# A change to a kernel

A Trainium2 kernel in Tile for eight cores. Each change is traced through the code before it is run; then its result is given, and at the end why.

## The inputs

From the reference program:

~~~python
D_MODEL = 1024
BATCH = 1
SEQ = 256
DEPTH = 2
N_META = 16
D_FF = 2816
REC_WIDTH = 512
REC_BLOCKS = 8
REC_BLOCK_DIM = REC_WIDTH // REC_BLOCKS
CONV_WIDTH = 4
LRU_C = 8.0
N_Q_HEADS = 8
N_KV_HEADS = 2
Q_PER_KV = N_Q_HEADS // N_KV_HEADS
HEAD_DIM = 64
ATTN_WIDTH = N_Q_HEADS * HEAD_DIM
KV_WIDTH = N_KV_HEADS * HEAD_DIM
WINDOW = 128
BLOCK = 128
ROPE_DIM = HEAD_DIM // 4
ROPE_THETA = 500000.0
D_IN = 2 * REC_WIDTH + ATTN_WIDTH + 2 * KV_WIDTH
D_MIX = REC_WIDTH + ATTN_WIDTH
DEEPNORM_ALPHA = (2.0 * DEPTH) ** 0.25
DEEPNORM_BETA = (8.0 * DEPTH) ** -0.25
LN_EPS = 1e-5
RMS_EPS = 1e-6
NEG_INF = -1e30
kernel_name = "hybrid_rglru_swa_sink_macaron_deepnorm"
~~~

The reference program's inputs, by name, type and shape, before any split over the cores:

~~~text
x: bfloat16 [1, 256, 1024]
meta_tokens: bfloat16 [16, 1024]
ffn1_w_gate: bfloat16 [2, 1024, 2816]
ffn1_w_up: bfloat16 [2, 1024, 2816]
ffn1_w_down: bfloat16 [2, 2816, 1024]
ln1_g: bfloat16 [2, 1024]
ln1_b: bfloat16 [2, 1024]
w_in: bfloat16 [2, 1024, 1792]
conv_w: bfloat16 [2, 4, 512]
conv_b: bfloat16 [2, 512]
gate_a_w: bfloat16 [2, 8, 64, 64]
gate_a_b: bfloat16 [2, 512]
gate_x_w: bfloat16 [2, 8, 64, 64]
gate_x_b: bfloat16 [2, 512]
lru_lambda: bfloat16 [2, 512]
attn_sinks: bfloat16 [2, 8]
norm_rec_g: bfloat16 [2, 512]
norm_attn_g: bfloat16 [2, 512]
w_out: bfloat16 [2, 1024, 1024]
ln2_g: bfloat16 [2, 1024]
ln2_b: bfloat16 [2, 1024]
ffn2_w_gate: bfloat16 [2, 1024, 2816]
ffn2_w_up: bfloat16 [2, 1024, 2816]
ffn2_w_down: bfloat16 [2, 2816, 1024]
ln3_g: bfloat16 [2, 1024]
ln3_b: bfloat16 [2, 1024]
~~~

## The kernel

This version passes the check below.

~~~python
import contextlib
import numpy as np
import concourse.tile as tile
from concourse import mybir, bass, masks
BF = mybir.dt.bfloat16
F32 = mybir.dt.float32
I32 = mybir.dt.int32
ACTF = mybir.ActivationFunctionType
ALU = mybir.AluOpType
AX = mybir.AxisListType
G8 = [list(range(8))]
ALPHA = float((2.0 * 2) ** 0.25)
T = 17
N = 136
Q = 68
MAGIC = float(0x5F3759DF)
MESH = ("core_a", "core_b", "hbm")
def input_shard_spec():
    s = {}
    for f in ("ffn1", "ffn2"):
        s[f + "_w_gate"] = (None, None, MESH)
        s[f + "_w_up"] = (None, None, MESH)
        s[f + "_w_down"] = (None, MESH, None)
    s["conv_w"] = (None, None, MESH)
    for n in ("conv_b", "gate_a_b", "gate_x_b", "lru_lambda", "attn_sinks"):
        s[n] = (None, MESH)
    s["gate_a_w"] = (None, MESH, None, None)
    s["gate_x_w"] = (None, MESH, None, None)
    return s
def _tables():
    pos = np.arange(272, dtype=np.float32)
    inv = np.float32(500000.0) ** (-np.arange(0, 16, 2, dtype=np.float32) / np.float32(16))
    ang = pos[None, :] * inv.astype(np.float32)[:, None]
    c = np.ones((128, 272), np.float32)
    s = np.zeros((128, 272), np.float32)
    for base in (0, 64):
        for j in range(16):
            c[base + j] = np.cos(ang[j % 8])
            s[base + j] = np.sin(ang[j % 8])
    c[:64] *= 0.125
    s[:64] *= 0.125
    return c, s
def _mask():
    q = np.arange(272)[:, None]
    k = np.arange(272)[None, :]
    ok = (k <= q) & ((k < 16) | (q - k < 128))
    m = np.where(ok, 0.0, -1e30).astype(np.float32)
    return np.ascontiguousarray(m.reshape(4, Q, 272).transpose(1, 0, 2))
def kernel(tc, ins, outs):
    nc = tc.nc
    es = contextlib.ExitStack()
    with es:
        K(tc, ins, outs, es).build()
COST = {"V": (0.07, 1.05e-3), "A": (0.06, 0.85e-3), "G": (0.1, 2.2e-3), "P": (0.0, 0.5e-3)}
class InOrder:
    def __init__(self, k, key, eng):
        self._k, self._key, self._eng = k, key, eng
    def __getattr__(self, name):
        fn = getattr(self._eng, name)
        def call(*a, **kw):
            r = fn(*a, **kw)
            if not isinstance(r, bass.BassInstruction):
                return r
            self._k.charge(self._key, a[0] if a else kw["out"])
            return self._k.tc.keep_in_program_order(r)
        return call
class K:
    def __init__(self, tc, ins, outs, es):
        self.tc, self.nc, self.ins, self.outs, self.es = tc, tc.nc, ins, outs, es
        nc = self.nc
        self.free, self.now, self.late = dict.fromkeys(COST, 0.0), 0.0, 0.0
        self.V, self.A, self.G, self.P = (InOrder(self, k, e) for k, e in
                                          zip("VAGP", (nc.vector, nc.scalar, nc.gpsimd, nc.tensor)))
        P = lambda n, b: es.enter_context(tc.sbuf_pool(name=n, bufs=b))
        self.cp = P("const", 1)
        self.wp = P("wts", 1)
        self.xp = P("xch", 1)
        self.wk = P("work", 1)
        self.pp = [es.enter_context(tc.psum_pool(name=f"ps{hf}", bufs=4)) for hf in range(2)]
    def charge(self, key, out):
        n = 1
        for d in out.shape[1:]:
            n *= d
        c0, c1 = COST[key]
        start = max(self.now, self.free[key])
        self.late = max(self.late, start - self.now)
        self.free[key] = start + c0 + c1 * n
    def mm(self, *a, **k):
        return self.P.matmul(*a, **k)
    def pin(self, ins):
        return self.tc.keep_in_program_order(ins)
    def spin(self, n):
        ps = self.ps(0, [128, N])
        for _ in range(n):
            self.mm(ps[:], self.ident[:], self.zero[:], start=True, stop=True)
    def pump(self, n, anchor=None):
        while n > 0 and self.pend and self.pend[0][0] not in self.held:
            n -= 1
            ins = self.pend.pop(0)[1]()
            if anchor is not None:
                self.tc.add_manual_dep(ins.ins, anchor.ins.name,
                                       mybir.DependencyInfo(mybir.DependencyClass.Sync, mybir.DependencyReason.DATA),
                                       reason="weights wait their window")
    def need(self, tag):
        for n in range(len(self.pend), 0, -1):
            if self.pend[n - 1][0] == tag:
                return self.pump(n)
    def tr(self, *a, **k):
        return self.P.transpose(*a, **k)
    def ps(self, hf, shape, dt=F32):
        return self.pp[hf].tile(shape, dt, name=f"ps{hf}")
    def setup(self):
        nc, ins, cp, wp = self.nc, self.ins, self.cp, self.wp
        self.zero = cp.tile([128, N], BF, name="zero")
        nc.vector.memset(self.zero[:], 0.0)
        self.ident = cp.tile([128, 128], BF, name="ident")
        masks.make_identity(nc, self.ident[:])
        xt = cp.tile([Q, 4, 1024], BF, name="xt")
        x = ins["x"][0]
        a_, q = nc.scalar, nc.sync
        a_.dma_start(out=xt[0:16, 0, :], in_=ins["meta_tokens"][:, :])
        a_.dma_start(out=xt[16:Q, 0, :], in_=x[0:52, :])
        q.dma_start(out=xt[:, 1, :], in_=x[52:52 + Q, :])
        a_.dma_start(out=xt[:, 2, :], in_=x[52 + Q:52 + 2 * Q, :])
        a_.dma_start(out=xt[:, 3, :], in_=x[52 + 2 * Q:256, :])
        self.xt = xt
        self.w = {}
        for l in range(2):
            for f in ("ffn1", "ffn2"):
                if (l, f) == (1, "ffn2"):
                    self.w[l, f] = self.w[0, "ffn1"]
                    continue
                wg = wp.tile([128, 8, 384], BF, name=f"{f}g{l}")
                wu = wp.tile([128, 8, 384], BF, name=f"{f}u{l}")
                wd = wp.tile([128, 3, 1024], BF, name=f"{f}d{l}")
                nc.vector.memset(wg[:, :, 352:384], 0.0)
                nc.vector.memset(wu[:, :, 352:384], 0.0)
                nc.vector.memset(wd[96:128, 2, :], 0.0)
                self.w[l, f] = (wg, wu, wd)
        self.pend, self.held = [], {(1, "wo"), (1, "ffn2")}
        self.load_ffn(0, "ffn1")
        self.pump(4)
        pt = cp.tile([128, 128], BF, name="pt")
        nc.vector.memset(pt[:], 0.0)
        p_ = nc.gpsimd
        self.lam = cp.tile([64, 2], BF, name="lam")
        with nc.allow_non_contiguous_dma(reason="128 words"):
            p_.dma_start(out=self.lam[:], in_=ins["lru_lambda"][:, :].rearrange("l p -> p l"))
        gw = cp.tile([64, 2, 128], BF, name="gw")
        p_.dma_start(out=gw[:, :, 0:64], in_=ins["gate_a_w"][:, :, :, :].rearrange("l h i j -> i (l h) j"))
        p_.dma_start(out=gw[:, :, 64:128], in_=ins["gate_x_w"][:, :, :, :].rearrange("l h i j -> i (l h) j"))
        p_.dma_start(out=pt[118:126, 0:64], in_=ins["conv_w"][:, :, :].rearrange("l k c -> (l k) c"))
        p_.dma_start(out=pt[114:116, 0:64], in_=ins["conv_b"][:, :])
        p_.dma_start(out=pt[114:116, 64:128], in_=ins["conv_b"][:, :])
        p_.dma_start(out=pt[112:114, 0:64], in_=ins["gate_a_b"][:, :])
        p_.dma_start(out=pt[112:114, 64:128], in_=ins["gate_x_b"][:, :])
        self.pt, self.gw = pt, gw
        pid = nc.sync.partition_id()
        kvh = pid // 4
        self.pump(3)
        self.sink = cp.tile([Q, 2], BF, name="sink")
        c_np, s_np = _tables()
        self.ctab = cp.tile([128, 272], F32, name="ctab")
        self.stab = cp.tile([128, 272], F32, name="stab")
        self.mask = cp.tile([Q, 4, 272], BF, name="mask")
        ct, st = nc.inline_tensor(c_np, name="ctab_c"), nc.inline_tensor(s_np, name="stab_c")
        mk = nc.inline_tensor(_mask().astype(mybir.dt.np(BF)), name="mask_c")
        for i, n in enumerate(("ln1_g", "ln1_b", "ln2_g", "ln2_b", "ln3_g", "ln3_b")):
            q.dma_start(out=pt[16 * i:16 * i + 16, :], in_=ins[n][:, :].rearrange("l (t p) -> (l t) p", p=128))
        q.dma_start(out=pt[96:112, 0:64], in_=ins["norm_rec_g"][:, :].rearrange("l (t p) -> (l t) p", p=64))
        q.dma_start(out=pt[96:112, 64:128], in_=ins["norm_attn_g"][:, :].rearrange("l (t p) -> (l t) p", p=64))
        D = lambda o, i, tag: self.pend.append((tag, lambda: q.dma_start(out=o, in_=i)))
        wo = wp.tile([128, 8, 1024], BF, name="wo")
        self.wv = {}
        for l in range(2):
            if l == 1:
                self.load_ffn(0, "ffn2")
                self.load_ffn(1, "ffn1")
            win = wp.tile([128, 8, 384], BF, name=f"win{l}")
            wv = self.wv[l] = wp.tile([128, 8, 64], BF, name=f"wv{l}")
            nc.vector.memset(win[:, :, 256:384], 0.0)
            src = ins["w_in"][l].rearrange("(k p) c -> p k c", p=128)
            D(win[:, :, 128:192], src[:, :, bass.ds(pid * 64 + 1024, 64)], (l, "win"))
            D(win[:, :, 192:256], src[:, :, bass.ds(kvh * 64 + 1536, 64)], (l, "win"))
            D(wv[:], src[:, :, bass.ds(kvh * 64 + 1664, 64)], (l, "win"))
            D(win[:, :, 0:64], src[:, :, bass.ds(pid * 64, 64)], (l, "win"))
            D(win[:, :, 64:128], src[:, :, bass.ds(pid * 64 + 512, 64)], (l, "win"))
            if l == 0:
                D(self.ctab[:], ct[:, :], (l, "win"))
                D(self.stab[:], st[:, :], (l, "win"))
                D(self.mask[:], mk[:, :, :], (l, "win"))
                for i in range(2):
                    D(self.sink[:, i:i + 1], ins["attn_sinks"][i:i + 1, :].broadcast_to([Q, 1]), (l, "win"))
            for h in range(2):
                for r in range(0, 8, 2):
                    D(wo[64 * h:64 * h + 64, r:r + 2, :],
                      ins["w_out"][l, 512 * h + 64 * r:512 * h + 64 * r + 128, :].rearrange("(r p) d -> p r d", p=64), (l, "wo"))
            self.w[l, "win"], self.w[l, "wo"] = win, wo
        self.load_ffn(1, "ffn2")
        self.pump(11)
    def prep_win(self, l):
        win, wv, e = self.w[l, "win"], self.wv[l], self.G
        for o, i in ((256, 128), (320, 192)):
            e.tensor_scalar(win[:, :, o:o + 8], win[:, :, i + 8:i + 16], -1.0, None, ALU.mult)
            e.tensor_copy(win[:, :, o + 8:o + 16], win[:, :, i:i + 8])
        e.tensor_copy(win[:, :, 288:320], wv[:, :, 0:32])
        e.tensor_copy(win[:, :, 352:384], wv[:, :, 32:64])
    def load_ffn(self, l, f):
        nc, ins = self.nc, self.ins
        wg, wu, wd = self.w[l, f]
        g = ins[f + "_w_gate"][l].rearrange("(k p) c -> p k c", p=128)
        u = ins[f + "_w_up"][l].rearrange("(k p) c -> p k c", p=128)
        D = lambda o, i: self.pend.append(((l, f), lambda: nc.sync.dma_start(out=o, in_=i)))
        for k in (0, 4):
            D(wg[:, k:k + 4, 0:352], g[:, k:k + 4, :])
            D(wu[:, k:k + 4, 0:352], u[:, k:k + 4, :])
        d = ins[f + "_w_down"][l]
        D(wd[:, 0, :], d[0:128, :])
        D(wd[:, 1, :], d[128:256, :])
        D(wd[0:96, 2, :], d[256:352, :])
    def setup1(self):
        nc, cp = self.nc, self.cp
        self.ones = cp.tile([128, 128], BF, name="ones")
        nc.vector.memset(self.ones[:], 1.0 / 1024)
        self.blk = cp.tile([128, 128], BF, name="blk")
        nc.vector.memset(self.blk[:], 0.0)
        nc.vector.memset(self.blk[0:64, 0:64], 1.0 / 512)
        nc.vector.memset(self.blk[64:128, 64:128], 1.0 / 512)
        self.cw = cp.tile([64, 2, 4, 2, 128], BF, name="cw")
        nc.vector.memset(self.cw[:], 0.0)
        self.xr = [cp.tile([64, 3 + 272], BF, name=f"xr{l}") for l in range(2)]
        self.kb = [cp.tile([64, 272], BF, name=f"kb{l}") for l in range(2)]
        self.vp = [cp.tile([Q, 4, 128], BF, name=f"vp{l}") for l in range(2)]
        for l in range(2):
            nc.vector.memset(self.xr[l][:, 0:3], 0.0)
            nc.vector.memset(self.vp[l][:, :, 0:64], 0.0)
    def setup2(self):
        nc, cp, V, A = self.nc, self.cp, self.V, self.A
        pp = self.ps(0, [128, 128], BF)
        self.tr(pp[:], self.pt[:], self.ident[:])
        p32 = self.p32 = cp.tile([128, 128], F32, name="p32")
        V.tensor_copy(p32[:], pp[:])
        pg = self.pg = cp.tile([128, 128], F32, name="pg")
        V.tensor_scalar(pg[:], p32[:], 0.375, None, ALU.mult)
        cbb = cp.tile([64, 2], BF, name="cbb")
        V.tensor_copy(cbb[:], p32[0:64, 114:116])
        self.gbias = cp.tile([128, 2], F32, name="gbias")
        pb = self.ps(0, [128, 2])
        for l in range(2):
            self.mm(pb[:, l:l + 1], self.gw[:, l, :], cbb[:, l:l + 1], start=True, stop=True)
        V.tensor_add(self.gbias[:], pb[:], p32[:, 112:114])
        V.tensor_scalar(self.gbias[:], self.gbias[:], 0.5, None, ALU.mult)
    def setup3(self):
        nc, cp, V, A = self.nc, self.cp, self.V, self.A
        sp = cp.tile([64, 2], F32, name="sp")
        t1 = cp.tile([64, 2], F32, name="sp1")
        A.activation(sp[:], self.lam[:], ACTF.Relu, scale=-1.0)
        A.activation(t1[:], self.lam[:], ACTF.Abs)
        A.activation(t1[:], t1[:], ACTF.Exp, scale=-1.0)
        A.activation(t1[:], t1[:], ACTF.Ln, bias=1.0)
        self.warm(ACTF.Exp)
        self.c8 = cp.tile([64, 2], F32, name="c8")
        self.nc8 = cp.tile([64, 2], F32, name="nc8")
        self.G.tensor_add(sp[:], sp[:], t1[:])
        self.G.tensor_scalar(self.c8[:], sp[:], -4.0, None, ALU.mult)
        self.G.tensor_scalar(self.nc8[:], sp[:], 4.0, None, ALU.mult)
    def prep_mix(self, l):
        for k in range(4):
            sc = self.p32[0:64, 118 + 4 * l + k:119 + 4 * l + k]
            self.V.tensor_scalar(self.cw[:, l, k, 0, :], self.gw[:, l, :], sc, None, ALU.mult)
            self.V.tensor_scalar(self.cw[:, l, k, 1, 64:128], self.ident[0:64, 0:64], sc, None, ALU.mult)
    def load_h0(self):
        nc = self.nc
        pid = nc.vector.partition_id()
        self.h, self.ah = [None, None], [None, None]
        for hf in range(2):
            h0 = self.hbufs[(0, "mix"), hf]
            for j in range(2):
                i = 2 * hf + j
                pt = self.ps(hf, [128, 8, Q], BF)
                for d in range(8):
                    self.tr(pt[:, d, :], self.xt[:, i, 128 * d:128 * d + 128], self.ident[0:Q, 0:Q])
                o = h0[:, 4 * j:4 * j + 4, :, :].rearrange("p r d t -> p d r t")
                s = pt[:].rearrange("p d (r t) -> p d r t", t=T)
                self.V.tensor_copy(o, s)
            ah = self.wk.tile([128, 8, T], F32, name=f"ah{hf}")
            self.V.tensor_copy(ah[:], h0[:, bass.ds(pid, 1), :, :].rearrange("p r d t -> p (r d) t"))
            self.h[hf], self.ah[hf] = h0, ah[:]
    def rsqrt(self, v, tag, shape):
        V = self.V
        tl = lambda n, dt=F32: self.wk.tile(shape, dt, name=f"{n}{tag}")
        yi, t, w, r, yn = tl("nwi", I32), tl("nwt"), tl("nww"), tl("nwr"), tl("nwy")
        V.tensor_scalar(yi[:], v.bitcast(I32), -0.5, MAGIC, ALU.mult, ALU.add)
        y = yi[:].bitcast(F32)
        yield 0.2
        V.tensor_tensor(t[:], y, y, ALU.mult)
        yield 0.2
        V.tensor_tensor(w[:], t[:], v, ALU.mult)
        yield 0.2
        V.scalar_tensor_tensor(r[:], w[:], -10.0 / 3.0, w[:], ALU.add, ALU.mult)
        yield 0.2
        V.scalar_tensor_tensor(yn[:], r[:], 5.0, y, ALU.add, ALU.mult)
        yield 0.2
        return yn[:]
    def ln(self, pr, gi, l, hf):
        wk, V, A, G = self.wk, self.V, self.A, self.G
        z = wk.tile([128, 8, T], F32, name=f"z{hf}")
        zz = wk.tile([128, 8, 2, T], BF, name=f"zz{hf}")
        V.scalar_tensor_tensor(z[:], self.ah[hf], ALPHA, pr, ALU.mult, ALU.add)
        yield 0.3
        A.activation(zz[:, :, 1, :], z[:], ACTF.Square)
        V.tensor_copy(zz[:, :, 0, :], z[:])
        yield 0.3
        st = self.ps(hf, [128, 2, T])
        for d in range(8):
            self.mm(st[:], self.ones[:], zz[:, d, :, :], start=(d == 0), stop=(d == 7))
        yield 0.4
        mc = wk.tile([128, T], F32, name=f"mc{hf}")
        m2 = wk.tile([128, T], F32, name=f"m2{hf}")
        v = wk.tile([128, T], F32, name=f"v{hf}")
        b3 = lambda a: a.unsqueeze(1).broadcast_to([128, 8, T])
        col = lambda tl, i: tl[:, 16 * i + 8 * l:16 * i + 8 * l + 8].unsqueeze(2).broadcast_to([128, 8, T])
        zg = wk.tile([128, 8, T], F32, name=f"zg{hf}")
        V.tensor_copy(mc[:], st[:, 0, :])
        yield 0.2
        G.tensor_tensor(zg[:], z[:], b3(mc[:]), ALU.subtract)
        G.tensor_tensor(zg[:], zg[:], col(self.pg, gi), ALU.mult)
        V.scalar_tensor_tensor(m2[:], mc[:], -1.0, mc[:], ALU.mult, ALU.mult)
        yield 0.2
        V.scalar_tensor_tensor(v[:], st[:, 1, :], 1e-5, m2[:], ALU.add, ALU.add)
        yield 0.2
        y = yield from self.rsqrt(v[:], f"{hf}", [128, T])
        hg = wk.tile([128, 8, T], F32, name=f"hg{hf}")
        V.tensor_tensor(hg[:], zg[:], b3(y), ALU.mult)
        yield 0.3
        hb = self.hbt[hf][:, 0:N].rearrange("p (d t) -> p d t", t=T)
        V.tensor_tensor(hb, hg[:], col(self.p32, gi + 1), ALU.add)
        ah = wk.tile([128, 8, T], F32, name=f"ah{hf}")
        self.later[hf] = lambda: G.tensor_tensor(ah[:], hg[:], col(self.p32, gi + 1), ALU.add)
        self.ah[hf] = ah[:]
        return hb
    def gather_h(self, hf, tag):
        cc = self.cc
        h = self.hbufs[tag, hf]
        sem = self.sem()
        inc = cc.remote_dma_broadcast_einops(h[:].rearrange("p r d t -> p r (d t)"), self.hbt[hf][:, 0:N],
                                             remote_sem=sem, repeat="R p f -> S p R f")
        cc.wait_inc(sem, inc, acquire=[h[:]])
        self.later[hf]()
        self.h[hf] = h
    def silu(self, ps, act, m, hf):
        sg = self.wk.tile([128, N], F32, name=f"sg{hf}{m}")
        self.A.activation(sg[:], ps[:, 0, :], ACTF.Tanh, scale=0.5)
        self.V.scalar_tensor_tensor(sg[:], sg[:], 1.0, ps[:, 0, :], ALU.add, ALU.mult)
        self.V.scalar_tensor_tensor(act[:, m, :], sg[:], 0.25, ps[:, 1, :], ALU.mult, ALU.mult)
    def ffn_first(self, l, f):
        wg, wu, wd = self.w[l, f]
        ps = {}
        for hf in range(2):
            for m in range(3):
                ps[hf, m] = self.ps(hf, [128, 2, N])
        self.act = [self.wk.tile([128, 3, N], BF, name=f"act{hf}") for hf in range(2)]
        for d0 in (0, 4):
            for hf in range(2):
                for m in range(3):
                    for j, w_ in enumerate((wg, wu)):
                        for d in range(d0, d0 + 4):
                            self.mm(ps[hf, m][:, j, :], w_[:, d, 128 * m:128 * m + 128], self.h[hf][:, :, d, :],
                                    start=(d == 0 and j == 0), stop=(d == 7), skip_group_check=True)
                    if d0 == 4:
                        self.silu(ps[hf, m], self.act[hf], m, hf)
    def ffn_gu(self, l, f, hf):
        if hf == 0:
            self.need((l, f))
            self.start = self.clock[0]
            yield 0.0
        else:
            yield max(0.0, self.start + 5.0 - self.clock[1])
        wg, wu, wd = self.w[l, f]
        h = self.h[hf]
        act = self.act[hf] = self.wk.tile([128, 3, N], BF, name=f"act{hf}")
        for m in range(3):
            ps = self.ps(hf, [128, 2, N])
            for w_, j in ((wg, 0), (wu, 1)):
                for d in range(8):
                    ins = self.mm(ps[:, j, :], w_[:, d, 128 * m:128 * m + 128], h[:, :, d, :], start=(d == 0), stop=(d == 7))
            self.pump(1, ins)
            yield 0.5
            self.silu(ps, act, m, hf)
            yield 0.6
    def ffn_down(self, l, f, hf):
        wk, cc = self.wk, self.cc
        wd = self.w[l, f][2]
        act = self.act[hf]
        src = wk.tile([128, 8, 8, T], BF, name=f"src{hf}")
        grp = ((0, 3), (3, 3), (6, 2))
        pds = [self.ps(hf, [128, n, N]) for _, n in grp]
        for k in range(3):
            for (d0, n), pd in zip(grp, pds):
                for j in range(n):
                    c = 128 * (d0 + j)
                    self.mm(pd[:, j, :], wd[:, k, c:c + 128], act[:, k, :], start=(k == 0 and j == 0), stop=(k == 2),
                            skip_group_check=True)
        yield 1.5
        for i, ((d0, n), pd) in enumerate(zip(grp, pds)):
            o = src[:, :, d0:d0 + n, :].rearrange("p s d t -> p d s t")
            i_ = pd[:].rearrange("p d (s t) -> p d s t", t=T)
            if i == 0:
                self.V.tensor_copy(o, i_)
            else:
                self.A.activation(o, i_, ACTF.Copy)
        if f == "ffn1" and hf == 0:
            self.prep_mix(l)
        yield 0.4
        rb = self.rbufs[l, f, hf]
        sem = self.sem()
        inc = cc.remote_dma_broadcast_einops(rb[:], src[:].rearrange("p s d t -> p s (d t)"), remote_sem=sem,
                                             rearrange="R p S f -> S p R f")
        cc.wait_inc(sem, inc, acquire=[rb[:]])
        yield 1.9
    def ffn_b(self, l, f, hf):
        rb = self.rbufs[l, f, hf]
        pr = self.ps(hf, [128, N])
        for r in range(8):
            ins = self.mm(pr[:], self.ident[:], rb[:, r, :], start=(r == 0), stop=(r == 7))
        self.pump(2 - hf, ins)
        yield 0.6
        hb = yield from self.ln(pr[:].rearrange("p (d t) -> p d t", t=T), 0 if f == "ffn1" else 4, l, hf)
        if (l, f) == (1, "ffn2"):
            yield 0.3
            self.finish(hb, hf)
        else:
            self.gather_h(hf, (l, f))
            yield 1.8
    def finish(self, hb, hf):
        wk, cc, nc = self.wk, self.cc, self.nc
        pt = self.ps(hf, [128, 2, 128])
        for d in range(8):
            g, j = d // 2, d % 2
            self.mm(pt[32 * g:32 * g + 32, j, :], self.hbt[hf][:, T * d:T * d + 32], self.ident[:],
                    start=True, stop=True, tile_position=(0, 32 * g), skip_group_check=True)
        ot = wk.tile([128, 256], BF, name=f"ot{hf}")
        self.V.tensor_copy(ot[:], pt[:].rearrange("p j q -> p (j q)"))
        ob = self.obufs[hf]
        sem = self.sem()
        inc = cc.remote_dma_broadcast_einops(ob[:], ot[:], remote_sem=sem, repeat="R p f -> S p R f")
        cc.wait_inc(sem, inc, acquire=[ob[:]])
        out = self.outs[0][0]
        o4 = ob[:].rearrange("(g p) r c -> g p r c", p=32)
        if hf == 0:
            for g in range(4):
                c = slice(256 * g, 256 * g + 256)
                nc.sync.dma_start(out=out[1:120, c].rearrange("(r t) d -> t r d", t=T), in_=ob[32 * g:32 * g + T, 1:8, :])
            nc.sync.dma_start(out=out[0, :].rearrange("(g c) -> g c", g=4), in_=o4[:, 16, 0, :])
        else:
            for g in range(4):
                c = slice(256 * g, 256 * g + 256)
                e = nc.sync if g % 2 == 0 else nc.scalar
                e.dma_start(out=out[120:256, c].rearrange("(r t) d -> t r d", t=T), in_=ob[32 * g:32 * g + T, :, :])
    def mixer(self, l, hf):
        wk, cc, V, A, G = self.wk, self.cc, self.V, self.A, self.G
        h, win, wo = self.h[hf], self.w[l, "win"], self.w[l, "wo"]
        xr, kb, vp = self.xr[l], self.kb[l], self.vp[l]
        c0, nk, nkt = N * hf, N * (hf + 1), 2 * (hf + 1)
        f32 = lambda n, p=128: wk.tile([p, N], F32, name=f"{n}{hf}")
        def proj(m, ps):
            for d in range(8):
                ins = self.mm(ps[:], win[:, d, 128 * m:128 * m + 128], h[:, :, d, :], start=(d == 0), stop=(d == 7))
            self.pump(1, ins)
            return ps
        p1 = proj(1, self.ps(hf, [128, N]))
        yield 0.6
        qc, qs, vt = f32("qc"), f32("qs"), wk.tile([128, N], BF, name=f"vt{hf}")
        V.tensor_tensor(qc[:], p1[:], self.ctab[:, c0:c0 + N], ALU.mult)
        p2 = proj(2, self.ps(hf, [128, N]))
        yield 0.6
        A.activation(vt[:], p2[:], ACTF.Copy)
        V.tensor_tensor(qs[:], p2[:], self.stab[:, c0:c0 + N], ALU.mult)
        p0 = proj(0, self.ps(hf, [128, N]))
        yield 0.2
        qb = wk.tile([64, N], BF, name=f"qb{hf}")
        V.tensor_tensor(qb[:], qc[0:64, :], qs[0:64, :], ALU.add)
        V.tensor_tensor(kb[:, c0:c0 + N], qc[64:128, :], qs[64:128, :], ALU.add)
        yield 0.4
        A.activation(xr[:, 3 + c0:3 + c0 + N], p0[0:64, :], ACTF.Copy)
        g2 = f32("g2")
        gs = f32("gs")
        A.activation(gs[64:128, :], p0[64:128, :], ACTF.Copy)
        A.activation(g2[64:128, :], p0[64:128, :], ACTF.Square, scale=float(np.sqrt(0.044715)))
        scs = []
        for j in range(2):
            sc = self.ps(hf, [Q, 273])
            self.mm(sc[:, 0:nk], qb[:, Q * j:Q * j + Q], kb[:, 0:nk], start=True, stop=False, skip_group_check=True)
            self.mm(sc[:, 0:nk], self.ident[0:Q, 0:Q], self.mask[:, 2 * hf + j, 0:nk], start=False, stop=True, skip_group_check=True)
            self.mm(sc[:, nk:nk + 1], self.ident[0:Q, 0:Q], self.sink[:, l:l + 1], start=False, stop=True, skip_group_check=True)
            scs.append(sc)
        yield 0.3
        gx = self.ps(hf, [128, 2, N])
        for i in range(2):
            for k in range(4):
                ins = self.mm(gx[:, i, :], self.cw[:, l, k, i, :], xr[:, c0 + k:c0 + k + N], start=(k == 0), stop=(k == 3))
        self.pump(1, ins)
        nm = [wk.tile([Q, 1], F32, name=f"nm{hf}{j}") for j in range(2)]
        sm = [wk.tile([Q, 1], F32, name=f"sm{hf}{j}") for j in range(2)]
        pe = [wk.tile([Q, 273], F32, name=f"pe{j}") for j in range(2)]
        pn = wk.tile([Q, 2, 272], BF, name=f"pn{hf}")
        V.tensor_reduce(nm[0][:], scs[0][:, 0:nk + 1], AX.X, ALU.max, negate=True)
        yield 0.3
        V.tensor_reduce(nm[1][:], scs[1][:, 0:nk + 1], AX.X, ALU.max, negate=True)
        A.activation(pe[0][:, 0:nk + 1], scs[0][:, 0:nk + 1], ACTF.Exp, bias=nm[0][:], accum_out=sm[0][:])
        pv = self.ps(hf, [Q, 2, 128], BF)
        for j in range(2):
            self.tr(pv[:, j, :], vt[:, Q * j:Q * j + Q], self.ident[:])
        yield 0.2
        th, a, ty = f32("th"), f32("a", 64), f32("ty", 64)
        c8, nc8 = self.c8[:, l:l + 1], self.nc8[:, l:l + 1]
        A.activation(th[:], gx[:, 0, :], ACTF.Tanh, scale=0.5, bias=self.gbias[:, l:l + 1])
        V.scalar_tensor_tensor(g2[64:128, :], g2[64:128, :], 1.0, gs[64:128, :], ALU.add, ALU.mult)
        yield 0.3
        A.activation(pe[1][:, 0:nk + 1], scs[1][:, 0:nk + 1], ACTF.Exp, bias=nm[1][:], accum_out=sm[1][:])
        V.reciprocal(sm[0][:], sm[0][:])
        V.tensor_scalar(pn[:, 0, 0:nk], pe[0][:, 0:nk], sm[0][:], None, ALU.mult)
        yield 0.3
        A.activation(a[:], th[0:64, :], ACTF.Exp, scale=c8, bias=c8)
        V.reciprocal(sm[1][:], sm[1][:])
        V.tensor_scalar(pn[:, 1, 0:nk], pe[1][:, 0:nk], sm[1][:], None, ALU.mult)
        yield 0.3
        A.activation(ty[:], th[0:64, :], ACTF.Tanh, scale=nc8, bias=nc8)
        a2 = f32("a2", 64)
        G.tensor_tensor(a2[:], a[:], a[:], ALU.mult)
        for x in range(2):
            A.activation(vp[:, 2 * hf:2 * hf + 2, 64 + 32 * x:96 + 32 * x], pv[:, :, 64 * x + 32:64 * x + 64], ACTF.Copy)
        yield 0.3
        xc = f32("xc")
        A.activation(xc[64:128, :], gx[64:128, 1, :], ACTF.Identity, bias=self.p32[64:128, 114 + l:115 + l])
        u, ix, iu = f32("u", 64), f32("ix", 64), f32("iu", 64)
        V.scalar_tensor_tensor(u[:], a2[:], 1.0, ty[:], ALU.add, ALU.mult)
        yield 0.1
        V.scalar_tensor_tensor(ix[:], th[64:128, :], 1.0, xc[64:128, :], ALU.add, ALU.mult)
        G.tensor_tensor(iu[:], ix[:], u[:], ALU.mult)
        A.activation(g2[64:128, :], g2[64:128, :], ACTF.Tanh, scale=float(np.sqrt(2 / np.pi)))
        pT = self.ps(hf, [Q, 4, N], BF)
        for kt in range(nkt):
            for j in range(2):
                ins = self.tr(pT[:, kt, Q * j:Q * j + Q], pn[:, j, Q * kt:Q * kt + Q], self.ident[0:Q, 0:Q])
        self.pump(1, ins)
        yield 0.2
        pTs = wk.tile([Q, 4, N], BF, name=f"pTs{hf}")
        V.tensor_copy(pTs[:, 0:nkt, :], pT[:, 0:nkt, :])
        po = self.ps(hf, [128, N])
        for kt in range(nkt):
            self.mm(po[:], vp[:, kt, :], pTs[:, kt, :], start=(kt == 0), stop=(kt == nkt - 1))
        y = wk.tile([128, N], BF, name=f"y{hf}")
        A.activation(y[64:128, :], po[64:128, :], ACTF.Copy)
        yield 0.1
        rs = yield from self.rsqrt(u[:], f"u{hf}", [64, N])
        ge, hs = f32("ge", 64), f32("hs", 64)
        V.scalar_tensor_tensor(ge[:], g2[64:128, :], 1.0, gs[64:128, :], ALU.add, ALU.mult)
        yield 0.2
        V.scalar_tensor_tensor(iu[:], iu[:], 0.5 * 0.375, rs, ALU.mult, ALU.mult)
        yield 0.3
        V.tensor_tensor_scan(hs[:], a[:], iu[:], 0.0 if hf == 0 else self.hlast[l], ALU.mult, ALU.add)
        self.hlast[l] = hs[:, N - 1:N]
        yield 0.4
        V.scalar_tensor_tensor(y[0:64, :], hs[:], 0.5, ge[:], ALU.mult, ALU.mult)
        yield 0.3
        yb = self.ybufs[l, hf]
        sem = self.sem()
        inc = cc.remote_dma_broadcast_einops(yb[:], y[:].rearrange("p (s t) -> p s t", t=T), remote_sem=sem,
                                             rearrange="R p S f -> S p R f")
        cc.wait_inc(sem, inc, acquire=[yb[:]])
        yield 1.1
        sq = wk.tile([128, 8, T], BF, name=f"sq{hf}")
        V.tensor_tensor(sq[:], yb[:], yb[:], ALU.mult)
        yg = wk.tile([128, 8, T], F32, name=f"yg{hf}")
        G.tensor_tensor(yg[:], yb[:], self.pg[:, 96 + 8 * l:104 + 8 * l].unsqueeze(2).broadcast_to([128, 8, T]), ALU.mult)
        yield 0.3
        ps = self.ps(hf, [128, T])
        for r in range(8):
            ins = self.mm(ps[:], self.blk[:], sq[:, r, :], start=(r == 0), stop=(r == 7))
        self.need((l, "wo"))
        self.pump(1, ins)
        yield 0.4
        v = wk.tile([128, T], F32, name=f"v{hf}")
        V.tensor_scalar(v[:], ps[:], 1e-6, None, ALU.add)
        yield 0.2
        r_ = yield from self.rsqrt(v[:], f"{hf}", [128, T])
        yn = wk.tile([128, 8, T], BF, name=f"yn{hf}")
        V.tensor_tensor(yn[:], yg[:], r_.unsqueeze(1).broadcast_to([128, 8, T]), ALU.mult)
        yield 0.3
        pm = self.ps(hf, [128, 8, T])
        for d in range(8):
            for r in range(8):
                ins = self.mm(pm[:, d, :], wo[:, r, 128 * d:128 * d + 128], yn[:, r, :], start=(r == 0), stop=(r == 7))
        if hf == 1:
            self.held.clear()
        self.pump(1, ins)
        yield 2.0
        yield from self.ln(pm[:], 2, l, hf)
        self.gather_h(hf, (l, "mix"))
        yield 1.8
    def half(self, hf):
        for l in range(2):
            if l:
                yield from self.ffn_gu(l, "ffn1", hf)
            yield from self.ffn_down(l, "ffn1", hf)
            if hf == 0:
                self.need((l, "win"))
                self.prep_win(l)
            yield from self.ffn_b(l, "ffn1", hf)
            yield from self.mixer(l, hf)
            yield from self.ffn_gu(l, "ffn2", hf)
            yield from self.ffn_down(l, "ffn2", hf)
            yield from self.ffn_b(l, "ffn2", hf)
    def warm(self, f):
        d = self.wk.tile([128, 1], F32, name="warm")
        self.A.activation(d[:], self.ident[:, 0:1], f)
    def sem(self):
        s = self.sems[0]
        self.sems = self.sems[1:]
        return s
    def build(self):
        tc, nc = self.tc, self.nc
        self.setup()
        xp = self.xp
        self.hbufs, self.rbufs, self.ybufs, self.obufs = {}, {}, {}, {}
        for hf in range(2):
            for f in ("ffn1", "ffn2"):
                self.rbufs[0, f, hf] = self.rbufs[1, f, hf] = xp.tile([128, 8, N], BF, name=f"rb{f}{hf}")
            for f in ("ffn1", "mix", "ffn2"):
                self.hbufs[(0, f), hf] = self.hbufs[(1, f), hf] = xp.tile([128, 8, 8, T], BF, name=f"hb{f}{hf}")
            for l in range(2):
                self.ybufs[l, hf] = xp.tile([128, 8, T], BF, name=f"yb{l}{hf}")
            self.obufs[hf] = xp.tile([128, 8, 256], BF, name=f"ob{hf}")
        shared = []
        for d in (self.hbufs, self.rbufs, self.ybufs, self.obufs):
            for t in d.values():
                if all(t is not u for u in shared):
                    shared.append(t)
        shared = [t[:] for t in shared]
        self.hlast, self.later = {}, [None, None]
        self.hbt = [self.cp.tile([128, 160], BF, name=f"hbt{hf}") for hf in range(2)]
        for hf in range(2):
            nc.vector.memset(self.hbt[hf][:, N:160], 0.0)
        with tc.collective(replica_groups=G8, shared_outs=shared, sems=24) as cc:
            self.cc = cc
            self.sems = list(cc.sems)
            self.setup1()
            self.spin(24)
            self.load_h0()
            self.setup3()
            self.ffn_first(0, "ffn1")
            self.setup2()
            gens = [self.half(0), self.half(1)]
            clock = self.clock = [0.0, 1.7]
            self.free = dict.fromkeys(COST, 0.0)
            done = [0, 0]
            while any(g is not None for g in gens):
                hf = min((h for h in range(2) if gens[h] is not None), key=lambda h: clock[h] + 0.3 * h)
                if gens[0] is not None and done[1] + 1 >= done[0]:
                    hf = 0
                done[hf] += 1
                self.now, self.late = clock[hf], 0.0
                try:
                    dt = next(gens[hf])
                    clock[hf] += dt + self.late
                except StopIteration:
                    gens[hf] = None
~~~

## The check

Each version is built for the chip and then run in the instruction-level simulator with its race detector on. The run must end, and the outputs must be finite and agree with the reference within bounds. A version can fail by a data race, a semaphore race, a deadlock, NaN or inf, wrong values, a read of memory that it has not written, or a refusal by the build. The simulator fills memory that was never written with NaN and refuses most reads of bytes that still belong to an earlier tile. Tile gives a tile its slot at its first write; tiles of one tag take their slots in the order in which the code first writes them, while other ready work may be reordered; a deadlock over slots is found when the kernel is built.

## Change 1, to the kernel above

~~~diff
--- before.py
+++ after.py
@@ -51,6 +51,8 @@
     es = contextlib.ExitStack()
     with es:
         K(tc, ins, outs, es).build()
+ISSUED = {"matmul", "transpose", "activation", "tensor_copy", "tensor_tensor", "tensor_scalar", "tensor_reduce",
+          "scalar_tensor_tensor", "tensor_tensor_scan", "reciprocal", "tensor_add"}
 COST = {"V": (0.07, 1.05e-3), "A": (0.06, 0.85e-3), "G": (0.1, 2.2e-3), "P": (0.0, 0.5e-3)}
 class InOrder:
     def __init__(self, k, key, eng):
@@ -58,17 +60,18 @@
     def __getattr__(self, name):
         fn = getattr(self._eng, name)
         def call(*a, **kw):
+            if name in ISSUED:
+                self._k.charge(self._key, a[0] if a else kw["out"])
             r = fn(*a, **kw)
             if not isinstance(r, bass.BassInstruction):
                 return r
-            self._k.charge(self._key, a[0] if a else kw["out"])
             return self._k.tc.keep_in_program_order(r)
         return call
 class K:
     def __init__(self, tc, ins, outs, es):
         self.tc, self.nc, self.ins, self.outs, self.es = tc, tc.nc, ins, outs, es
         nc = self.nc
-        self.free, self.now, self.late = dict.fromkeys(COST, 0.0), 0.0, 0.0
+        self.free, self.now, self.late, self.fill = dict.fromkeys(COST, 0.0), 0.0, 0.0, False
         self.V, self.A, self.G, self.P = (InOrder(self, k, e) for k, e in
                                           zip("VAGP", (nc.vector, nc.scalar, nc.gpsimd, nc.tensor)))
         P = lambda n, b: es.enter_context(tc.sbuf_pool(name=n, bufs=b))
@@ -76,13 +79,18 @@
         self.wp = P("wts", 1)
         self.xp = P("xch", 1)
         self.wk = P("work", 1)
-        self.pp = [es.enter_context(tc.psum_pool(name=f"ps{hf}", bufs=4)) for hf in range(2)]
+        self.pp = [es.enter_context(tc.psum_pool(name=f"ps{hf}", bufs=4 - hf)) for hf in range(2)]
+        self.pz = es.enter_context(tc.psum_pool(name="pz", bufs=1))
     def charge(self, key, out):
         n = 1
         for d in out.shape[1:]:
             n *= d
         c0, c1 = COST[key]
         start = max(self.now, self.free[key])
+        if key == "P" and self.fill:
+            n_ = int((start - self.free[key]) * 0.6 / 0.26)
+            if n_:
+                self.spin(n_)
         self.late = max(self.late, start - self.now)
         self.free[key] = start + c0 + c1 * n
     def mm(self, *a, **k):
@@ -90,9 +98,9 @@
     def pin(self, ins):
         return self.tc.keep_in_program_order(ins)
     def spin(self, n):
-        ps = self.ps(0, [128, N])
+        ps = self.pz.tile([128, 512], F32, name="pz")
         for _ in range(n):
-            self.mm(ps[:], self.ident[:], self.zero[:], start=True, stop=True)
+            self.tc.keep_in_program_order(self.nc.tensor.matmul(ps[:], self.ident[:], self.zero[:], start=True, stop=True))
     def pump(self, n, anchor=None):
         while n > 0 and self.pend and self.pend[0][0] not in self.held:
             n -= 1
@@ -111,7 +119,7 @@
         return self.pp[hf].tile(shape, dt, name=f"ps{hf}")
     def setup(self):
         nc, ins, cp, wp = self.nc, self.ins, self.cp, self.wp
-        self.zero = cp.tile([128, N], BF, name="zero")
+        self.zero = cp.tile([128, 512], BF, name="zero")
         nc.vector.memset(self.zero[:], 0.0)
         self.ident = cp.tile([128, 128], BF, name="ident")
         masks.make_identity(nc, self.ident[:])
@@ -372,10 +380,9 @@
     def ffn_gu(self, l, f, hf):
         if hf == 0:
             self.need((l, f))
-            self.start = self.clock[0]
-            yield 0.0
         else:
-            yield max(0.0, self.start + 5.0 - self.clock[1])
+            while (l, f) not in self.downed:
+                yield None
         wg, wu, wd = self.w[l, f]
         h = self.h[hf]
         act = self.act[hf] = self.wk.tile([128, 3, N], BF, name=f"act{hf}")
@@ -395,12 +402,14 @@
         src = wk.tile([128, 8, 8, T], BF, name=f"src{hf}")
         grp = ((0, 3), (3, 3), (6, 2))
         pds = [self.ps(hf, [128, n, N]) for _, n in grp]
-        for k in range(3):
-            for (d0, n), pd in zip(grp, pds):
-                for j in range(n):
-                    c = 128 * (d0 + j)
-                    self.mm(pd[:, j, :], wd[:, k, c:c + 128], act[:, k, :], start=(k == 0 and j == 0), stop=(k == 2),
-                            skip_group_check=True)
+        for ks, gs in (((0, 1), (0, 1)), ((0, 1), (2,)), ((2,), (0, 1, 2))):
+            for k in ks:
+                for i in gs:
+                    (d0, n), pd = grp[i], pds[i]
+                    for j in range(n):
+                        c = 128 * (d0 + j)
+                        self.mm(pd[:, j, :], wd[:, k, c:c + 128], act[:, k, :], start=(k == 0 and j == 0), stop=(k == 2),
+                                skip_group_check=True)
         yield 1.5
         for i, ((d0, n), pd) in enumerate(zip(grp, pds)):
             o = src[:, :, d0:d0 + n, :].rearrange("p s d t -> p d s t")
@@ -409,6 +418,7 @@
                 self.V.tensor_copy(o, i_)
             else:
                 self.A.activation(o, i_, ACTF.Copy)
+        self.downed[l, f] = self.clock[hf]
         if f == "ffn1" and hf == 0:
             self.prep_mix(l)
         yield 0.4
@@ -495,7 +505,9 @@
             self.mm(sc[:, nk:nk + 1], self.ident[0:Q, 0:Q], self.sink[:, l:l + 1], start=False, stop=True, skip_group_check=True)
             scs.append(sc)
         yield 0.3
-        gx = self.ps(hf, [128, 2, N])
+        bank = self.ps(hf, [128, 400])
+        gx = bank[:, 0:2 * N].rearrange("p (i t) -> p i t", t=N)
+        pv = bank[0:Q, 2 * N:2 * N + 128].bitcast(BF).rearrange("p (j c) -> p j c", j=2)
         for i in range(2):
             for k in range(4):
                 ins = self.mm(gx[:, i, :], self.cw[:, l, k, i, :], xr[:, c0 + k:c0 + k + N], start=(k == 0), stop=(k == 3))
@@ -508,7 +520,6 @@
         yield 0.3
         V.tensor_reduce(nm[1][:], scs[1][:, 0:nk + 1], AX.X, ALU.max, negate=True)
         A.activation(pe[0][:, 0:nk + 1], scs[0][:, 0:nk + 1], ACTF.Exp, bias=nm[0][:], accum_out=sm[0][:])
-        pv = self.ps(hf, [Q, 2, 128], BF)
         for j in range(2):
             self.tr(pv[:, j, :], vt[:, Q * j:Q * j + Q], self.ident[:])
         yield 0.2
@@ -616,6 +627,7 @@
         d = self.wk.tile([128, 1], F32, name="warm")
         self.A.activation(d[:], self.ident[:, 0:1], f)
     def sem(self):
+        self.log.append((len(self.sems), round(self.now + self.late, 2)))
         s = self.sems[0]
         self.sems = self.sems[1:]
         return s
@@ -638,6 +650,7 @@
                 if all(t is not u for u in shared):
                     shared.append(t)
         shared = [t[:] for t in shared]
+        self.downed, self.log = {}, []
         self.hlast, self.later = {}, [None, None]
         self.hbt = [self.cp.tile([128, 160], BF, name=f"hbt{hf}") for hf in range(2)]
         for hf in range(2):
@@ -646,23 +659,28 @@
             self.cc = cc
             self.sems = list(cc.sems)
             self.setup1()
-            self.spin(24)
+            self.spin(9)
             self.load_h0()
             self.setup3()
             self.ffn_first(0, "ffn1")
             self.setup2()
             gens = [self.half(0), self.half(1)]
             clock = self.clock = [0.0, 1.7]
-            self.free = dict.fromkeys(COST, 0.0)
-            done = [0, 0]
+            self.free, self.fill = dict.fromkeys(COST, 0.0), True
+            done, stuck = [0, 0], False
             while any(g is not None for g in gens):
                 hf = min((h for h in range(2) if gens[h] is not None), key=lambda h: clock[h] + 0.3 * h)
-                if gens[0] is not None and done[1] + 1 >= done[0]:
+                if gens[0] is not None and (done[1] + 1 >= done[0] or stuck):
                     hf = 0
-                done[hf] += 1
-                self.now, self.late = clock[hf], 0.0
+                self.now, self.late, stuck = clock[hf], 0.0, False
                 try:
                     dt = next(gens[hf])
+                    if dt is None:
+                        stuck = True
+                        clock[hf] = max(clock[hf], clock[0])
+                        continue
+                    done[hf] += 1
                     clock[hf] += dt + self.late
                 except StopIteration:
                     gens[hf] = None
+            print("EST", self.log)
~~~

### Trace

1. Diff in order.
 - `ISSUED` and `call`: the charge moves ahead of the engine call.
 - `fill`: new flag.
 - Pools: `ps0` has 4 banks, `ps1` has 3, new `pz` has 1.
 - `charge`: may emit `spin` matmuls before a TensorE instruction.
 - `spin`: writes a `pz` tile [128, 512], going round the wrapper.
 - `zero`: widened to [128, 512].
 - `ffn_gu`: half 1 yields None until `downed`.
 - `ffn_down`: matmul order changed, `downed` set.
 - Mixer: `gx` and `pv` become views of one tile, `bank` [128, 400].
 - `sem` logs; `build` spins 9 and handles None.

2. Charge. Is every wrapped name covered, and is the output found? V, A, G and P issue matmul, transpose, activation, tensor_copy, tensor_tensor, tensor_scalar, tensor_reduce, scalar_tensor_tensor, tensor_tensor_scan, reciprocal and tensor_add. All eleven are in `ISSUED`, and every call passes its output first, so `a[0]` is the output. The estimates therefore keep their meaning.

3. Can `charge` recurse or use an unset name? `spin` calls `self.nc.tensor.matmul` directly, so there is no recursion. `fill` is set before the wrappers exist, and becomes True only after `setup2`, long after `ident` and `zero` are written.

4. Spin operands. `zero` is memset over all 512 columns by `nc.vector.memset(self.zero[:], 0.0)`. Out [128, 512] fp32 is 2048 bytes, exactly one bank, and N=512 is the limit the Trainium skill's PSUM page gives. Each `spin` takes a fresh tile of tag `pz` with one slot. The prior tile's only accessors are earlier TensorE matmuls, so the slot frees in queue order; nothing reads it. Even if a spin fell between two matmuls of an open accumulation group, that group lies in another bank, and `start=True` clears only the `pz` bank. Closed.

5. Bank count: 4 + 3 + 1 = 8, all eight. The `zero` tile grows by (512-136)*2 = 752 bytes in a partition. Weights are about 86 KB, exchange about 31 KB, and const and work do not bring it near 208 KiB. No sum is needed.

6. Three slots for half 1: is any tile still to be accessed, in code order, after the third next tile of `ps1` is first written?
 - `load_h0`: two tiles, each copied out at once.
 - `ffn_first`: three tiles, alive together, exactly three slots; their silus are emitted at d0=4, before half 1 starts `ffn_down`.
 - `ffn_down`: three `pds`, all first written in order 0, 1, 2 (g0 and g1 at k=0, then g2). All evacuated before `pr`.
 - `pr`, `st`: `z` reads `pr` before `st` is written.
 - Mixer: p1, p2, p0 take three. sc0 needs p1 free: its reader `qc` is emitted. sc1 needs p2: `vt` and `qs` emitted. `bank` needs p0: `xr`, `gs`, `g2` emitted before the scores. pT needs sc0: the reduce and exp of j=0 emitted. po needs sc1: exp of j=1 emitted. `ps` needs `bank`: `th`, the two `vp` copies and `xc` all emitted. `pm` needs pT: `pTs` emitted. `st` needs po: `y` emitted.
 - `ffn_gu`: three tiles, each with silu emitted a segment later, before the next tile.
 Each wait points backward in code order, so no cycle arises. Half 0 keeps four slots with one tile fewer in the mixer.

7. `bank` geometry. 400 fp32 are 1600 bytes, within a bank. `gx` = columns 0 to 271 as [128, 2, 136]. `pv` = columns 272 to 399 on 68 partitions, 128 words, bitcast to 256 bf16, viewed as [68, 2, 128]. A transpose of `vt[:, Q*j:Q*j+Q]` gives [68, 128], which fits. Output dtype bf16 equals the input dtype. Each run starts at a 4-byte boundary (1088 and 1344 bytes) and has even length, so the paired-word writes land right.

8. Written bits in `bank`. Does a transpose destroy `gx`? The PSUM page says it clears the bank's bits and leaves the other data. Both `gx` groups end with `stop=(k == 3)` before the first `tr`, and no later matmul adds to `gx`. i=1 with `start` clears i=0's bits too, after i=0 is complete. The values stand.

9. Bank conflict between TensorE transposing into `pv` and ScalarE reading `gx`? `th` is emitted after both transposes and touches the same tile; Tile serialises two engines on one bank of a tensor. The `xc` and `vp` reads are both ScalarE. VectorE reads neither `gx` nor `pv`. Ordered.

10. `ffn_down` order. Bank g0 (3*136*4 = 1632 bytes): k=0 j=0 starts, j=1 and 2 find cleared bits and overwrite; then k=1 adds j=0..2; k=2 adds last. g2: k=0, k=1, then k=2 likewise. Every group sees k=0 for all j before k=1, so sums are complete. Evacuation follows all of them.

11. Scheduler loop with None. Half 1 enters `ffn_gu` with (0, ffn2) not in `downed`: None, `stuck`, `clock[1]` raised to at most `clock[0]`, count unchanged. Next trip `stuck` forces `hf = 0`, then clears. Half 0 goes through three m trips and the 1.5 yield, then sets `downed[l, f]`. Half 1 is released on its next turn. Keys (1, ffn1) and (1, ffn2) go the same way. When half 0 has ended all keys exist, so no endless loop.

12. Can half 1 overtake? Half 0 lost its `yield 0.0`, half 1 its counted first yield, so the counted segments match one to one. Half 1 runs only when `done[1] + 1 < done[0]`, so `kb`, `vp` and `hlast` of half 0 are emitted first.

13. Held weights: (1, wo) and (1, ffn2) load after half 1's layer-0 `pm` calls `held.clear()`. Does half 0 reach layer 1's `need((1, "wo"))` before that? Half 0 waits by clock; the lag at `ffn_gu` is about 4.8 (three times 1.1 plus 1.5), close to the former 5.0, while `need` lies a whole FFN and more later. The `wo` reads of half 0 precede those of half 1, so the overwrite is tracked after both.

14. The tags `pe0` and `pe1`, shared by the halves: half 1's exp may wait for half 0's `pn` multiply on VectorE, which for its data needs only its own earlier exp and reciprocal. The lag in layer 0 comes from 1.7 as before. No cycle shows.

15. Semaphores: 12 exchanges per half, 24 of 24. `log` and `downed` are assigned before the first `sem()`.

16. Weighing: no fault found. The riskiest new access is the bf16 `pv` view inside `bank`, through a bitcast to a narrower dtype whose builder code is not printed; its ordering is closed by `self.tr(pv[:, j, :], ...)` standing before the `th` activation on the same tile. The three-slot pool is closed by step 6. The forecast is a pass.

Verdict before the run: it passes the check (chance of passing: 85 in 100).

### Result

The version passed the check.

## Why change 1 passed

A near version deadlocked:

~~~text
concourse.bass_interp.DeadlockException: Deadlock detected!
Core 0, ins I-528, InstMatmult from kernel.py::61 deadlocked waiting for instruction I-537, InstMatmult from kernel.py::100 to start in instruction I-528
Core 0, ins I-530, InstMatmult from kernel.py::100 deadlocked waiting for instruction I-528, InstMatmult from kernel.py::61 to start in instruction I-530
Core 0, ins I-531, InstMatmult from kernel.py::100 deadlocked waiting for instruction I-530, InstMatmult from kernel.py::100 to start in instruction I-531
Core 0, ins I-532, InstMatmult from kernel.py::100 deadlocked waiting for instruction I-531, InstMatmult from kernel.py::100 to start in instruction I-532
[cut]
~~~

From that version to this one:

~~~diff
--- before.py
+++ after.py
@@ -52,4 +52,6 @@
     with es:
         K(tc, ins, outs, es).build()
+ISSUED = {"matmul", "transpose", "activation", "tensor_copy", "tensor_tensor", "tensor_scalar", "tensor_reduce",
+          "scalar_tensor_tensor", "tensor_tensor_scan", "reciprocal", "tensor_add"}
 COST = {"V": (0.07, 1.05e-3), "A": (0.06, 0.85e-3), "G": (0.1, 2.2e-3), "P": (0.0, 0.5e-3)}
 class InOrder:
@@ -59,8 +61,9 @@
         fn = getattr(self._eng, name)
         def call(*a, **kw):
+            if name in ISSUED:
+                self._k.charge(self._key, a[0] if a else kw["out"])
             r = fn(*a, **kw)
             if not isinstance(r, bass.BassInstruction):
                 return r
-            self._k.charge(self._key, a[0] if a else kw["out"])
             return self._k.tc.keep_in_program_order(r)
         return call
~~~

The easiest place to break is the filler emitted by `charge`. When `fill` is set, the key is "P" and the estimated gap gives a nonzero `n_`, `charge` calls `spin`, which creates matmuls and pins each with `self.tc.keep_in_program_order(...)`. Here `self._k.charge(...)` stands before `r = fn(*a, **kw)`, so the fillers are created and pinned first, and the wanted matmul is created and pinned after them. Creation order and pinning order agree.

The near version called `charge` between `r = fn(...)` and `keep_in_program_order(r)`. The wanted matmul was then created first and pinned last. The message shows part of the circle: I-528, from the wrapper, waits for I-537, a filler from `spin`, while I-530 waits for I-528, I-531 for I-530 and I-532 for I-531. The links from I-532 to I-537 are cut off, so that stretch is likely the same chain. `ISSUED` is needed because, before the call, the returned object cannot yet show whether an instruction was made.

The deciding rule is that an instruction must be pinned before the next instruction to be pinned on the same engine is created. It is read from the order of the calls in the two versions and from the message; the code of `keep_in_program_order` is not printed.

The passing kernel before change 1 had the old order in the wrapper too, but its `charge` emitted nothing.

On a chip. No chip run of this version is shown, and a pass in the simulator leaves that open.

The trace in hindsight. The forecast was right, but the trace missed the place that mattered most. Step 2 closed the moved charge with "The estimates therefore keep their meaning", and step 3 asked about recursion and unset names; neither compared creation with pinning order.

Step 12 is false in "Half 1 runs only when `done[1] + 1 < done[0]`": the test begins `gens[0] is not None`, so once half 0 has ended half 1 runs without it. Its conclusion stands, half 0 being fully emitted by then.

Step 13 rests on estimated clocks, and step 4's slot release on unprinted builder behaviour. The pass settles for the simulator the `pv` bitcast that step 16 left open.

To carry over. When a wrapper pins each instruction after creating it, and a hook in it can create and pin others on the same engine, check that the hook does not run between the wrapped instruction's creation and its pinning, so that both orders agree.
